# A change to a kernel

A Trainium2 kernel in Tile for eight cores. Each change is traced through the code before it is run; then its result is given, and at the end why.

## The inputs

From the reference program:

~~~python
D_MODEL = 1024
BATCH = 1
SEQ = 512
DEPTH = 1
N_HEADS = 8
HEAD_DIM = 64
ATTN_WIDTH = N_HEADS * HEAD_DIM
Q_BLOCK = 128
CONV_WIDTH = D_MODEL // 2
CONV_KERNEL = 31
N_EXPERTS = 32
TOP_K = 4
D_EXPERT = D_MODEL
SWIGLU_LIMIT = 7.0
SWIGLU_ALPHA = 1.702
MOE_BLOCK = 128
RMS_EPS = 1e-5
LN_EPS = 1e-5
N_MOD = 6
COL_SIZES = (CONV_WIDTH, CONV_WIDTH,
             ATTN_WIDTH, ATTN_WIDTH, ATTN_WIDTH,
             N_HEADS,
             D_MODEL, D_MODEL)
IN_COLS = sum(COL_SIZES)
kernel_name = "hybrid_conv_fox_moe_block"
_drawn_inputs = setup_float32
def setup_float32(seed: int = 0) -> dict:
    key = jax.random.key(0)
    ks = jax.random.split(key, 24)
    f32 = jnp.float32
    L, D = DEPTH, D_MODEL
    def nrm(k, shape, fan_in, mult=1.0):
        return jax.random.normal(k, shape, f32) * (mult * fan_in ** -0.5)
    return {
        "x": jax.random.normal(ks[0], (BATCH, SEQ, D), f32),
        "c": jax.random.normal(ks[1], (BATCH, D), f32),
        "w_ada": nrm(ks[2], (L, D, N_MOD * D), D, 0.5),
        "b_ada": 0.02 * jax.random.normal(ks[3], (L, N_MOD * D), f32),
        "norm1_g": 1.0 + 0.05 * jax.random.normal(ks[4], (L, D), f32),
        "w_in": nrm(ks[5], (L, D, IN_COLS), D),
        "b_forget": jax.random.uniform(ks[6], (L, N_HEADS), f32, 1.0, 4.0),
        "conv_w": nrm(ks[7], (L, CONV_KERNEL, CONV_WIDTH), CONV_KERNEL),
        "conv_b": 0.02 * jax.random.normal(ks[8], (L, CONV_WIDTH), f32),
        "conv_ln_g": 1.0 + 0.05 * jax.random.normal(ks[9], (L, CONV_WIDTH), f32),
        "conv_ln_b": 0.02 * jax.random.normal(ks[10], (L, CONV_WIDTH), f32),
        "w_conv_out": nrm(ks[11], (L, CONV_WIDTH, D), CONV_WIDTH),
        "w_attn_out": nrm(ks[12], (L, ATTN_WIDTH, D), ATTN_WIDTH),
        "w_out": nrm(ks[13], (L, D, D), D),
        "norm2_g": 1.0 + 0.05 * jax.random.normal(ks[14], (L, D), f32),
        "w_router": nrm(ks[15], (L, D, N_EXPERTS), D),
        "b_router": 0.01 * jax.random.normal(ks[16], (L, N_EXPERTS), f32),
        "w_exp_in": nrm(ks[17], (L, N_EXPERTS, D, 2 * D_EXPERT), D),
        "b_exp_in": 0.02 * jax.random.normal(ks[18], (L, N_EXPERTS, 2 * D_EXPERT), f32),
        "w_exp_out": nrm(ks[19], (L, N_EXPERTS, D_EXPERT, D), D_EXPERT),
        "b_exp_out": 0.02 * jax.random.normal(ks[20], (L, N_EXPERTS, D), f32),
        "final_g": 1.0 + 0.05 * jax.random.normal(ks[21], (D,), f32),
    }
def setup_float32(seed=0):
    import zlib
    import numpy as np
    out = dict(_drawn_inputs(seed))
    spreads = {}
    factors = {'norm1_g': 4.135,
     'conv_b': 6.753,
     'conv_ln_g': 5.32,
     'conv_ln_b': 23.459,
     'b_router': 14.196,
     'b_exp_in': 8.0,
     'b_exp_out': 24.911,
     'norm2_g': 3.296}
    for name, (base, spread) in spreads.items():
        noise = np.random.default_rng([zlib.crc32(name.encode()), seed]).standard_normal(out[name].shape)
        drawn = base * np.exp(spread * noise) if base else spread * noise
        out[name] = __import__('jax').numpy.asarray(drawn.astype(out[name].dtype))
    for name, factor in factors.items():
        out[name] = (out[name] * factor).astype(out[name].dtype)
    return out
def setup_inputs():
    return {k: jnp.asarray(v).astype(jnp.bfloat16) for k, v in setup_float32(0).items()}
~~~

## The kernel

This version passes the check below. Parts that the changes do not touch are left out, as marked.

~~~python
import ml_dtypes
import numpy as np
import concourse.bass as bass
from concourse import mybir
BF = mybir.dt.bfloat16
F32 = mybir.dt.float32
AF = mybir.ActivationFunctionType
OP = mybir.AluOpType
AX = mybir.AxisListType
GROUPS = [list(range(8))]
AXES = ("core_a", "core_b", "hbm")
P = 128
DBG = None
WARM1 = 6
SMAX = float(1.0 / (1.0 + np.exp(-1.702 * 7.0)))
def input_shard_spec():
    return {
        "w_ada": (None, None, AXES),
        "b_ada": (None, AXES),
        "b_forget": (None, AXES),
        "conv_w": (None, None, AXES),
        "conv_b": (None, AXES),
        "w_exp_in": (None, AXES, None, None),
        "b_exp_in": (None, AXES, None),
        "w_exp_out": (None, AXES, None, None),
    }
def _constants():
    i = np.arange(P)
    ident = np.eye(P)
    neg = np.where(i[None, :] > i[:, None], -1e30, 0.0)
    tri = (i[:, None] <= i[None, :]).astype(np.float32)
    ones = np.ones((P, P))
    iota = np.broadcast_to((i + 1.0)[None, :], (P, P))
    ident2 = (i[:, None] % 64 == np.arange(64)[None, :]).astype(np.float32)
    sel = (16 * np.arange(4)[None, :, None] + (i % 16)[:, None, None] == np.arange(64)[None, None, :]).reshape(P, 256)
    return np.concatenate([ident, neg, tri, ones, iota, ident2, sel], 1).astype(ml_dtypes.bfloat16)
def kernel(tc, ins, outs):
    nc = tc.nc
    dbg = DBG or (lambda *a: None)
    V, A, T, G, Y = nc.vector, nc.scalar, nc.tensor, nc.gpsimd, nc.sync
# ... lines 41 to 44 left out
    with ExitStack() as st:
        cp = st.enter_context(tc.tile_pool(name="const", bufs=1))
        ps1 = ExitStack()
        ps = ps1.enter_context(tc.tile_pool(name="ps", bufs=8, space=bass.MemoryType.PSUM))
        sched = st.enter_context(tc.manual_schedule())
        wp = st.enter_context(tc.tile_pool(name="wexp", bufs=14))
        stage = ExitStack()
        p1 = stage.enter_context(tc.tile_pool(name="p1", bufs=1))
        def bank(dt=F32):
            return ps.tile([P, 512] if dt == F32 else [P, 1024], dt, tag="b", name="b")
        def chunk(name, dt=BF):
            return wp.tile([P, 4096] if dt == BF else [P, 2048], dt, tag="w", name=name)
        def after(dma, *insts):
            for i in insts:
                tc.add_manual_dep(dma.ins, i.ins.name, mybir.DependencyInfo(mybir.DependencyClass.Sync, mybir.DependencyReason.DATA), reason="queue pacing")
            return dma
        A.preload_act_table_set("natural_log_exp_and_others")
        mTt = cp.tile([P, 8, 6], F32, name="mT")
        rcc = p1.tile([P, 4, 64], BF, name="rcc")
        rca = p1.tile([P, 4, 64], BF, name="rca")
        rg = p1.tile([P, 8, 2, 64], BF, name="rg")
        hall = cp.tile([P, 4, 1024], BF, name="hall")
        gl = cp.tile([P, 4, 4], F32, name="gl")
        ex1 = ExitStack()
        cc = ex1.enter_context(tc.collective(replica_groups=GROUPS, shared_outs=[mTt[:], rcc[:], rca[:], rg[:], hall[:], gl[:]], sems=6))
        def send(i, dst, src, **k):
            inc = cc.remote_dma_broadcast_einops(dst, src, remote_sem=cc.sems[i], **k)
            return lambda: cc.wait_inc(cc.sems[i], inc, acquire=[dst])
        c8 = cp.tile([P, 8], BF, name="c8")
        A.dma_start(out=c8[:], in_=ins["c"][0].rearrange("(k p) -> p k", p=P))
        wada = []
        for h in range(2):
            t = chunk("wada")[:, 0:3072].rearrange("p (k f) -> p k f", k=4)
            Y.dma_start(out=t, in_=ins["w_ada"][0, 512 * h:512 * (h + 1), :].rearrange("(k p) f -> p k f", p=P))
            wada.append(t)
        kc = cp.tile([P, 960], BF, name="kc")
        A.dma_start(out=kc[:], in_=cdram[:, :])
        ident, neg, tri, ones, iota = (kc[:, 128 * j:128 * (j + 1)] for j in range(5))
        ident2 = kc[:, 640:704]
        sel64 = kc[:, 704:960].rearrange("p (q f) -> p q f", q=4)
        xt = chunk("xt").rearrange("p (t d) -> p t d", t=4)
        xr = ins["x"][0].rearrange("(t p) d -> p t d", p=P)
        for t in range(4):
            Y.dma_start(out=xt[:, t], in_=xr[:, t])
        ones32 = cp.tile([P, P], F32, name="ones32")
        G.memset(ones32[:], 1.0)
        bada = cp.tile([P, 6], BF, name="bada")
        G.dma_start(out=bada[:], in_=ins["b_ada"][0].rearrange("(k p) -> p k", p=P))
        vecs = cp.tile([16, P], BF, name="vecs")
        G.dma_start(out=vecs[0:8], in_=ins["norm1_g"][:, :].rearrange("o (k p) -> (o k) p", p=P))
        G.dma_start(out=vecs[8:16], in_=ins["norm2_g"][:, :].rearrange("o (k p) -> (o k) p", p=P))
        cb = p1.tile([64, 1], BF, name="cb")
        G.dma_start(out=cb[:], in_=ins["conv_b"][:, :].rearrange("o p -> p o"))
        bfg = p1.tile([P, 1], BF, name="bfg")
        G.dma_start(out=bfg[:], in_=ins["b_forget"][:, :].to_broadcast([P, 1]))
        lnv = p1.tile([8, P], BF, name="lnv")
        G.dma_start(out=lnv[0:4].rearrange("q (r p) -> q r p", p=16), in_=ins["conv_ln_g"][0].rearrange("(r q p) -> q r p", q=4, p=16))
        G.dma_start(out=lnv[4:8].rearrange("q (r p) -> q r p", p=16), in_=ins["conv_ln_b"][0].rearrange("(r q p) -> q r p", q=4, p=16))
        cwv = p1.tile([16, P], BF, name="cwv")
        G.memset(cwv[:], 0.0)
        cwr = ins["conv_w"][0]
        G.dma_start(out=cwv[0:16, 0:64], in_=cwr[0:31:2, :])
        G.dma_start(out=cwv[0:15, 64:128], in_=cwr[1:31:2, :])
# ... lines 108 to 111 left out
        wzq, wzu, wzv, wzg0 = kf(ck, 0, P), kf(ck, 1024, P), kf(ck, 2048, 65), kf(ck, 2568, P)
        wsq, wsl, wsu, wzg1 = kf(cs_, 0, P), kf(cs_, 1024, P), kf(cs_, 2048, P), kf(cs_, 3072, P)
        wsv, wsg0, wsg1 = kf(cg, 0, 65), kf(cg, 520, P), kf(cg, 1544, P)
        win = ins["w_in"][0].rearrange("(k p) f -> p k f", p=P)
        win_dmas = []
        for t, dst, src, n in ((wzq, 0, 1024, 64), (wzq, 64, 1536, 64), (wzv, 64, 2560, 1), (wzv, 0, 2048, 64), (wzu, 64, 512, 64), (wzu, 0, 0, 64),
                               (wzg0, 0, 2568, 128), (wzg1, 0, 3592, 128)):
            win_dmas.append(Y.dma_start(out=t[:, :, dst:dst + n], in_=win[:, :, bass.ds(pid * n + src, n)]))
        def branch_weights(name):
            t = chunk(name).rearrange("p (q d) -> p q d", q=4)
            d = []
            for q in range(4):
                d.append(Y.dma_start(out=t[:, q], in_=ins[name][0].rearrange("(r q p) d -> q r p d", q=4, p=16)[q]))
            return t, d
# ... lines 126 to 150 left out
        exp_i = iter(exp_d)
        def load(n, *gate):
            for _ in range(n):
                _y, t, src = next(exp_i)
                d = Y.dma_start(out=t, in_=src)
                if gate:
                    after(d, *gate)
        ec = cp.tile([P, 8], F32, name="ec")
        A.activation(ec[:], c8[:], AF.Exp, scale=-1.0)
        V.tensor_scalar(ec[:], ec[:], 1.0, None, OP.add)
        V.reciprocal(ec[:], ec[:])
        V.tensor_tensor(ec[:], ec[:], c8[:], OP.mult)
        sT = cp.tile([P, 8, 2], BF, name="sT")
        V.tensor_copy(sT[:, :, 0], ec[:])
        V.tensor_tensor(sT[:, :, 1], ec[:], sT[:, :, 0], OP.subtract)
        i32 = cp.tile([P, P], F32, name="i32")
# ... lines 167 to 173 left out
        m6 = cp.tile([P, 6], F32, name="m6")
# ... lines 175 to 179 left out
        sh1, sc1, g1, sh2, sc2, g2 = (mT[:, 8 * j:8 * j + 8] for j in range(6))
        def warm(n):
            b = bank()
            for _ in range(n):
                T.matmul(b[:], ident, kc[:, 0:512], start=True, stop=True)
        xT = chunk("xT").rearrange("p (k f) -> p k f", k=8)
        ss = p1.tile([P, 4], F32, name="ss")
        junkA = p1.tile([P, 1024], BF, name="junkA", tag="t1")
        junkV = p1.tile([P, 1024], BF, name="junkV", tag="t2")
        for t in range(4):
            b = bank(BF)
            for k in range(8):
                T.transpose(b[:, 128 * k:128 * (k + 1)], xt[:, t, 128 * k:128 * (k + 1)], ident)
            (A.copy if t in (1, 3) else V.tensor_copy)(xT[:, :, 128 * t:128 * (t + 1)], b[:].rearrange("p (k f) -> p k f", k=8))
            if t in (0, 2):
                A.activation(junkA[:], xt[:, t], AF.Square, accum_out=ss[:, t:t + 1])
            elif t == 1:
                V.scalar_tensor_tensor(junkV[:], xt[:, t], 1.0, xt[:, t], OP.mult, OP.mult, accum_out=ss[:, t:t + 1])
        A.activation(junkA[:], xt[:, 3], AF.Square, accum_out=ss[:, 3:4])
        b = bank(BF)
        T.transpose(b[:, 0:16], vecs[:], ident[0:16, 0:16])
        T.transpose(b[:, 24:40], cwv[:], ident[0:16, 0:16])
        vT = cp.tile([P, 40], F32, name="vT")
        V.tensor_copy(vT[:, 0:16], b[:, 0:16])
        V.tensor_copy(vT[:, 24:40], b[:, 24:40])
        lnT, cwT = vT[:, 16:24], vT[:, 24:40]
        warm(WARM1)
        a1 = cp.tile([P, 8], F32, name="a1")
        V.scalar_tensor_tensor(a1[:], sc1, 1.0, vT[:, 0:8], OP.add, OP.mult)
        a2 = cp.tile([P, 8], F32, name="a2")
        shb = cp.tile([P, 8], BF, name="shb")
        shw = p1.tile([P, 8, P], BF, name="shw", tag="t3")
# ... lines 212 to 217 left out
        rs1 = p1.tile([P, 4], F32, name="rs1")
# ... lines 219 to 221 left out
        dgr = p1.tile([P, 4, P], F32, name="dgr", tag="dgr", bufs=2)
        for t in range(4):
            V.tensor_scalar(dgr[:, t], i32[:], rs1[:, t:t + 1], None, OP.mult)
        for k in range(8):
            V.scalar_tensor_tensor(wsl[:, k], wzq[:, k], a1[:, k:k + 1], wsq[:, k], OP.mult, OP.subtract)
        for k in range(8):
            A.activation(wsu[:, k], wzu[:, k], AF.Copy, scale=a1[:, k:k + 1])
        tri32 = cp.tile([P, P], F32, name="tri32")
        G.tensor_copy(tri32[:], tri)
        vh = p1.tile([P, 4, P], BF, name="vh")
        G.memset(vh[:], 1.0)
        vl = p1.tile([P, 4, P], BF, name="vl")
        G.memset(vl[:], 0.0)
        apad = p1.tile([P, 544], BF, name="apad")
        G.memset(apad[:], 0.0)
        cbf = p1.tile([64, 1], F32, name="cbf")
        G.tensor_copy(cbf[:], cb[:])
        G.tensor_scalar(a2[:], sc2, 1.0, None, OP.add)
        G.tensor_tensor(a2[:], a2[:], vT[:, 8:16], OP.mult)
        wd = p1.tile([P, 16, 64], BF, name="wd")
        zb = cp.tile([P, 4], F32, name="zb")
        nzb = cp.tile([P, 4], F32, name="nzb")
        def zmm(b, w, start, stop):
            for k in range(8):
                T.matmul(b[:], w[:, k], xT[:, k], start=(start and k == 0), stop=(stop and k == 7))
        def zbias(wr_):
            b = bank()
            for k in range(8):
                T.matmul(b[:, 0:1], wr_[:, k], shb[:, k:k + 1], start=(k == 0), stop=(k == 7))
            return b
        bq = bank()
# ... lines 253 to 258 left out
        for t in range(4):
            for k in range(8):
                T.matmul(pv[:, 65 * t:65 * t + 65], xT[:, k, 128 * t:128 * (t + 1)], wsv[:, k], start=(k == 0), stop=(k == 7))
        prs = bank()
        T.matmul(prs[:], ones32[:], dgr[:].rearrange("p t f -> p (t f)"), start=True, stop=True)
        zmm(bq, wsl, False, True)
        rsb = p1.tile([P, 512], F32, name="rsb")
        vb = p1.tile([P, 65], F32, name="vb")
        V.tensor_copy(zb[:, 0:1], b0[:, 0:1])
        V.tensor_copy(vb[:], pvb[:, 0:65])
        V.tensor_add(vb[:, 64:65], vb[:, 64:65], bfg[:])
        vf = p1.tile([P, 4, 65], F32, name="vf")
        for t in range(4):
            V.scalar_tensor_tensor(vf[:, t], pv[:, 65 * t:65 * t + 65], rs1[:, t:t + 1], vb[:], OP.mult, OP.add)
        fa = p1.tile([P, 4], F32, name="fa")
        fl = p1.tile([P, 4], F32, name="fl")
        V.tensor_copy(fl[:].unsqueeze(2), vf[:, :, 64:65])
        A.activation(fa[:], fl[:], AF.Abs)
        A.activation(fa[:], fa[:], AF.Exp, scale=-1.0)
        A.activation(fa[:], fa[:], AF.Ln, bias=1.0)
        ls = p1.tile([P, 4], F32, name="ls")
        V.scalar_tensor_tensor(ls[:], fl[:], 0.0, fa[:], OP.min, OP.subtract)
        A.copy(rsb[:], prs[:])
        pf = bank()
        T.matmul(pf[:, 0:4], tri32[:], ls[:], start=True, stop=False)
        for t in range(1, 4):
            T.matmul(pf[:, t:4], ones32[:], ls[:, 0:4 - t], start=False, stop=(t == 3))
        b1_ = zbias(wzu)
        bu = bank()
        zmm(bu, wsu, True, True)
        for k in range(8):
            A.activation(wsg0[:, k], wzg0[:, k], AF.Copy, scale=a1[:, k:k + 1])
        tq = p1.tile([P, 512], F32, name="zt", tag="zt", bufs=3)
        HI = p1.tile([P, 512], BF, name="HI")
        LO = p1.tile([P, 512], BF, name="LO")
        kh = p1.tile([64, 512], BF, name="kh")
        kl = p1.tile([64, 512], BF, name="kl")
        nf = p1.tile([P, 4], F32, name="nf")
        nf3 = p1.tile([P, 4, 3], BF, name="nf3")
        rem = p1.tile([P, 4], F32, name="rem")
        V.tensor_tensor(tq[:], bq[:], rsb[:], OP.mult)
        A.activation(HI[:], tq[:], AF.Identity, bias=zb[:, 0:1])
        V.tensor_scalar(nf[:], pf[:, 0:4], -8.0, None, OP.mult)
        V.tensor_copy(nf3[:, :, 0], nf[:])
        V.tensor_sub(rem[:], nf[:], nf3[:, :, 0])
        V.tensor_copy(nf3[:, :, 1], rem[:])
        V.tensor_sub(nf3[:, :, 2], rem[:], nf3[:, :, 1])
        G.tensor_copy(vh[:, :, 0:64], vf[:, :, 0:64])
        G.tensor_tensor(vl[:, :, 0:64], vf[:, :, 0:64], vh[:, :, 0:64], OP.subtract)
        G.tensor_tensor(wd[:], ident2.unsqueeze(1).to_broadcast([P, 16, 64]), cwT.unsqueeze(2).to_broadcast([P, 16, 64]), OP.mult)
        bf_ = bank(BF)
        for t in range(4):
            T.transpose(bf_[0:3, 128 * t:128 * (t + 1)], nf3[:, t, :], ident)
        fr = p1.tile([3, 512], BF, name="fr")
        V.scalar_tensor_tensor(LO[:], tq[:], zb[:, 0:1], HI[:], OP.add, OP.subtract)
        A.copy(fr[:], bf_[0:3, 0:512])
        V.tensor_copy(kh[:], HI[64:128])
        V.tensor_copy(kl[:], LO[64:128])
        V.tensor_copy(zb[:, 1:2], b1_[:, 0:1])
        V.tensor_scalar(nzb[:, 1:2], b1_[:, 0:1], -1.0, None, OP.mult)
        tu = p1.tile([P, 512], F32, name="zt", tag="zt", bufs=3)
        V.tensor_tensor(tu[:], bu[:], rsb[:], OP.mult)
        for k in range(8):
            G.tensor_scalar(wsg1[:, k], wzg1[:, k], a1[:, k:k + 1], None, OP.mult)
        sg = p1.tile([P, 512], F32, name="sg", tag="t4")
        A.activation(sg[64:128], tu[64:128], AF.Exp, scale=-1.0, bias=nzb[64:128, 1:2])
        A.activation(sg[64:128], sg[64:128], AF.Ln, bias=1.0)
        A.activation(sg[0:64], sg[64:128], AF.Exp, scale=-1.0)
        brb = p1.tile([64, 32], BF, name="brb")
        G.dma_start(out=brb[:], in_=ins["b_router"][:, :].to_broadcast([64, 32]))
        wr = p1.tile([P, 8, 32], BF, name="wr")
        G.dma_start(out=wr[:], in_=ins["w_router"][0].rearrange("(k p) f -> p k f", p=P))
        b2 = p1.tile([32, 1024], BF, name="b2")
        G.dma_start(out=b2[:], in_=ins["b_exp_out"][0])
        rowsel = cp.tile([P, 4, P], BF, name="rowsel")
        for e in range(4):
            G.tensor_copy(rowsel[:, e], ident[:, 32 * e:32 * e + 1].to_broadcast([P, P]))
        fgb = cp.tile([64, 1024], BF, name="fgb")
        G.dma_start(out=fgb[:], in_=ins["final_g"][:].unsqueeze(0).to_broadcast([64, 1024]))
        b1 = cp.tile([P, 2048], BF, name="b1")
        G.memset(b1[:], 0.0)
        for e in range(4):
            G.dma_start(out=b1[32 * e:32 * e + 1], in_=ins["b_exp_in"][0, e:e + 1, :])
        sh2r = p1.tile([64, 1024], F32, name="sh2r", tag="t6")
        def rows(src, dst, m):
            out = []
            for h in range(2):
                dg = p1.tile([P, 4, P], F32, name="dg", tag="dgr", bufs=2)
                for k in range(4):
                    G.tensor_scalar(dg[:, k], i32[:], src[:, 4 * h + k:4 * h + k + 1], None, OP.mult)
                out.append((dg, dst, m, h))
            return out
        def rows_mm(r):
            for dg, dst, m, h in r:
                b = bank()
                T.matmul(b[0:m, :], ones32[:, 0:m], dg[:].rearrange("p k f -> p (k f)"), start=True, stop=True)
                A.copy(dst[0:m, 512 * h:512 * (h + 1)], b[0:m, :])
        rsh = rows(sh2, sh2r, 64)
        sbs, pes = [], []
        for i in range(4):
            n = 128 * (i + 1)
            q0 = slice(128 * i, n)
            sb = bank()
            T.matmul(sb[:, 0:n], HI[0:64, q0], kh[:, 0:n], start=True, stop=False)
            T.matmul(sb[:, 0:n], LO[0:64, q0], kh[:, 0:n], start=False, stop=False)
            T.matmul(sb[:, 0:n], HI[0:64, q0], kl[:, 0:n], start=False, stop=False)
            T.matmul(sb[:, 128 * i:n], ident, neg, start=False, stop=False)
            T.matmul(sb[:, 0:n], ones[0:3, :], fr[:, 0:n], start=False, stop=True)
            sbs.append(sb)
        nm = p1.tile([P, 4], F32, name="nm")
        for i in range(4):
# ... lines 370 to 372 left out
            pe = p1.tile([P, 512], BF, name=f"pe{i}", tag=f"pe{i}")
            A.activation(pe[:, 0:n], sbs[i][:, 0:n], AF.Exp, bias=nm[:, i:i + 1], scale=0.125)
            pes.append(pe)
            if i == 1:
                V.scalar_tensor_tensor(apad[0:64, 30:542], tu[0:64], zb[0:64, 1:2], sg[0:64], OP.add, OP.mult)
                V.tensor_copy(apad[64:128, 29:541], apad[0:64, 30:542])
        b2_ = zbias(wzg0)
        V.tensor_scalar(nzb[:, 2:3], b2_[:, 0:1], -1.0, None, OP.mult)
        bg0 = bank()
        zmm(bg0, wsg0, True, True)
        pat = bank()
        ptbs = []
        for i in range(4):
            n = 128 * (i + 1)
            pt = bank(BF)
            for kb in range(i + 1):
                T.transpose(pt[:, 128 * kb:128 * (kb + 1)], pes[i][:, 128 * kb:128 * (kb + 1)], ident)
            ptb = p1.tile([P, 512], BF, name=f"ptb{i}", tag=f"ptb{i}")
            V.tensor_copy(ptb[:, 0:n], pt[:, 0:n])
            ptbs.append(ptb)
        pc = bank()
        for m in range(16):
            T.matmul(pc[0:64, :], wd[:, m], apad[:, 2 * m:2 * m + 512], start=(m == 0), stop=(m == 15))
        for i in range(4):
            q0 = slice(128 * i, 128 * (i + 1))
            for kb in range(i + 1):
                T.matmul(pat[:, q0], vh[:, kb, :], ptbs[i][:, 128 * kb:128 * (kb + 1)], start=(kb == 0), stop=False)
            for kb in range(i + 1):
                T.matmul(pat[:, q0], vl[:, kb, :], ptbs[i][:, 128 * kb:128 * (kb + 1)], start=False, stop=(kb == i))
        b3_ = zbias(wzg1)
        bg1 = bank()
        zmm(bg1, wsg1, True, True)
        sndc = p1.tile([64, 8, 64], BF, name="sndc")
        snda = p1.tile([64, 8, 64], BF, name="snda")
        isc = V.tensor_scalar(sndc[:], pc[0:64, :].rearrange("p (s f) -> p s f", s=8), cbf[:], None, OP.add)
        rcp = p1.tile([64, 512], F32, name="rcp", tag="t5")
        A.activation(rcp[:], pat[64:128, :], AF.Ln)
        A.activation(rcp[:], rcp[:], AF.Exp, scale=-1.0)
        isa = V.tensor_tensor(snda[:].rearrange("p s f -> p (s f)"), pat[0:64, :], rcp[:], OP.mult)
        dbg("sndc", sndc)
        dbg("snda", snda)
        sgt = p1.tile([P, 8, 2, 64], BF, name="sgt")
        V.tensor_scalar(nzb[:, 3:4], b3_[:, 0:1], -1.0, None, OP.mult)
        for w, bg in ((0, bg0), (1, bg1)):
            tg = p1.tile([P, 512], F32, name="zt", tag="zt", bufs=3)
            V.tensor_tensor(tg[:], bg[:], rsb[:], OP.mult)
            A.activation(tg[:], tg[:], AF.Exp, scale=-1.0, bias=nzb[:, 2 + w:3 + w])
            A.activation(tg[:], tg[:], AF.Ln, bias=1.0)
            A.activation(sgt[:, :, w, :], tg[:].rearrange("p (s f) -> p s f", s=8), AF.Exp, scale=-1.0)
        b = bank(BF)
        T.transpose(b[:, 0:8], lnv[:], ident[0:8, 0:8])
        V.tensor_copy(vT[:, 16:24], b[:, 0:8])
        load(1)
        load(3, isa)
        wc = send(1, rcc[:], sndc[:], rearrange="R (q p) S f -> S (R p) q f", sizes={"q": 4})
        wa = send(2, rca[:], snda[:], rearrange="R (q p) S f -> S (R p) q f", sizes={"q": 4})
        wc()
        wa()
        send(3, rg[:], sgt[:], rearrange="R p S g f -> S p R g f")()
        rows_mm(rsh)
# ... lines 433 to 435 left out
        mu = p1.tile([P, 64], F32, name="mu")
        V.tensor_scalar(mu[:], pmu[:, 0:64], 1.0 / 512, None, OP.mult)
        cen = p1.tile([P, 4, 64], F32, name="cen", tag="ptb0")
        V.tensor_tensor(cen[:], rcc[:], mu[:].unsqueeze(1).to_broadcast([P, 4, 64]), OP.subtract)
        sq = p1.tile([P, 4, 64], BF, name="sq")
        A.activation(sq[:], cen[:], AF.Square)
        for r in range(4):
            T.matmul(pmu[:, 64:128], ones, sq[:, r, :], start=(r == 0), stop=(r == 3))
        pao = bank()
# ... lines 445 to 447 left out
        g2b = cp.tile([P, 1024], F32, name="g2b")
        rg2 = rows(g2, g2b, P)
        V.tensor_tensor(cen[:], cen[:], lnT[:, 0:4].unsqueeze(2).to_broadcast([P, 4, 64]), OP.mult)
        rl = p1.tile([P, 64], F32, name="rl")
        V.tensor_scalar(rl[:], pmu[:, 64:128], 1.0 / 512, 1e-5, OP.mult, OP.add)
        A.activation(rl[:], rl[:], AF.Ln)
        A.activation(rl[:], rl[:], AF.Exp, scale=-0.5)
        V.tensor_tensor(cen[:], cen[:], rl[:].unsqueeze(1).to_broadcast([P, 4, 64]), OP.mult)
        V.tensor_tensor(cen[:], cen[:], lnT[:, 4:8].unsqueeze(2).to_broadcast([P, 4, 64]), OP.add)
        el = p1.tile([P, 4, 64], F32, name="el", tag="ptb1")
# ... lines 458 to 460 left out
        act = p1.tile([P, 4, 64], BF, name="act")
        V.tensor_tensor(act[:], el[:], cen[:], OP.mult)
        wr32 = p1.tile([P, 8, 32], F32, name="wr32")
        G.tensor_copy(wr32[:], wr[:])
        wra = p1.tile([P, 8, 32], F32, name="wra")
        G.tensor_tensor(wra[:], wr32[:], a2[:].unsqueeze(2).to_broadcast([P, 8, 32]), OP.mult)
        shr = p1.tile([P, 8, 64], F32, name="shr", tag="dgr", bufs=2)
        G.tensor_copy(shr[:], sh2.unsqueeze(2).to_broadcast([P, 8, 64]))
        xoT = p1.tile([P, 8, 64], F32, name="xoT")
        G.tensor_copy(xoT[:], xT[:, :, bass.ds(gpid * 64, 64)])
        ga2 = p1.tile([P, 8], F32, name="ga2")
        G.tensor_tensor(ga2[:], g1, a2[:], OP.mult)
        xa = p1.tile([P, 8, 64], F32, name="xa", tag="t5")
        G.tensor_tensor(xa[:], xoT[:], a2[:].unsqueeze(2).to_broadcast([P, 8, 64]), OP.mult)
        rows_mm(rg2)
        pco = bank()
# ... lines 477 to 482 left out
        m1 = p1.tile([P, 8, 64], F32, name="m1", tag="t1")
        m2 = p1.tile([P, 8, 64], F32, name="m2", tag="t2")
        mix = p1.tile([P, 8, 64], BF, name="mix", tag="pe0")
# ... lines 486 to 489 left out
        lb = p1.tile([64, 32], F32, name="lb")
        V.tensor_add(lb[:], plb[0:64, 0:32], brb[:])
        x2 = p1.tile([P, 8, 64], F32, name="x2", tag="t4")
        ub = p1.tile([P, 8, 64], BF, name="ub", tag="pe1")
        sq2 = p1.tile([P, 8, 64], BF, name="sq2", tag="pe2")
# ... lines 495 to 510 left out
        r2 = p1.tile([64, 1], F32, name="r2")
# ... lines 512 to 514 left out
        h2s = p1.tile([64, 1024], BF, name="h2s")
# ... lines 516 to 520 left out
        lg = p1.tile([64, 32], F32, name="lg")
        V.scalar_tensor_tensor(lg[:], pl[0:64, 0:32], r2[:], lb[:], OP.mult, OP.add)
        m8 = p1.tile([64, 8], F32, name="m8")
        V.max(m8[:], lg[:])
        nmx = p1.tile([64, 1], F32, name="nmx")
        V.tensor_scalar(nmx[:], m8[:, 0:1], -1.0, None, OP.mult)
        eg = p1.tile([64, 32], F32, name="egt")
        A.activation(eg[:], lg[:], AF.Exp, bias=nmx[:])
        A.preload_act_table_set("sigmoid_and_others")
        gs = p1.tile([64, 1], F32, name="gs")
        V.scalar_tensor_tensor(eg[:], lg[:], m8[:, 3:4], eg[:], OP.is_ge, OP.mult, accum_out=gs[:])
        V.reciprocal(gs[:], gs[:])
        gate = cp.tile([64, 32], F32, name="gate")
        igate = V.tensor_scalar(gate[:], eg[:], gs[:], None, OP.mult)
        load(2, igate)
        load(18)
        dbg("gate", gate)
        wgl = send(5, gl[:], gate[:], rearrange="R (q p) (S e) -> S (R p) q e", sizes={"q": 4, "e": 4})
        wh()
        wgl()
        ex1.close()
        x2t = cp.tile([64, 1024], F32, name="x2t")
        x2hl = cp.tile([64, 2, 1024], BF, name="x2hl")
        b = bank()
        T.transpose(b[0:32, 0:64], gate[:], i32[0:64, 0:64])
        gT = p1.tile([32, 64], BF, name="gT")
        V.tensor_copy(gT[:], b[0:32, 0:64])
# ... lines 548 to 558 left out
        ph = st.enter_context(tc.tile_pool(name="ph", bufs=1, space=bass.MemoryType.PSUM, reuse_waits="tile"))
        ps = st.enter_context(tc.tile_pool(name="ps2", bufs=2, space=bass.MemoryType.PSUM, reuse_waits="tile"))
        held = []
        for i in range(6):
            b = ph.tile([P, 512], F32, name=f"held{i}")
            T.matmul(b[:], ident, kc[:, 0:512], start=True, stop=True)
            held.append(b)
        mp = st.enter_context(tc.tile_pool(name="moe", bufs=1, reuse_waits="tile"))
        ind = mp.tile([P, 16], BF, name="ind")
# ... lines 568 to 575 left out
        cnt = mp.tile([1, 8], mybir.dt.int32, name="cnt")
        V.tensor_scalar(cnt[0:1, 0:4], pk[0:1, 0:4], 1.0, 128.0, OP.max, OP.min)
        pos = mp.tile([P, 4, 4], F32, name="pos")
# ... lines 579 to 581 left out
        yp = mp.tile([P, 4, 1024], BF, name="yp")
        ysum = mp.tile([P, 4, 1024], BF, name="ysum")
        def shapes():
            for e in range(4):
                n = nc.values_load(cnt[0:1, e:e + 1], engines=[mybir.EngineType.PE], min_val=1, max_val=128)
                T.move_shape([T.shape_register(e)], [[(1, n)]])
        def dyn(ap, e):
            return ap.shape_from_register(T.shape_register(e))
        def gather(e):
            cut = (lambda a: dyn(a, e)) if e else (lambda a: a)
            S = mp.tile([P, 4, P], BF, name="S", tag="S", bufs=2)
            Sg = mp.tile([P, 4, P], BF, name="Sg", tag="Sg", bufs=2)
# ... lines 594 to 597 left out
            xg = mp.tile([P, 8, P], BF, name="xg", tag="xg", bufs=2)
# ... lines 599 to 607 left out
        def expert(e, between):
            Sg = sgs[e]
            xg = xgs[e]
            hm = mp.tile([P, 8, P], BF, name="hm", tag="hm", bufs=2)
            for h in range(2):
# ... lines 613 to 621 left out
                sg_ = mp.tile([P, 512], F32, name="sg_", tag="sg_", bufs=2)
                A.activation(sg_[:], pg[:], AF.Sigmoid, scale=1.702)
                gm = mp.tile([P, 512], F32, name="gm", tag="gm", bufs=2)
                V.tensor_scalar(gm[:], pg[:], 7.0, None, OP.min)
                V.scalar_tensor_tensor(gm[:], sg_[:], SMAX, gm[:], OP.min, OP.mult)
                um = mp.tile([P, 512], F32, name="um", tag="um", bufs=2)
# ... lines 628 to 632 left out
            sT_ = mp.tile([P, 4, P], BF, name=f"ST{e}")
# ... lines 634 to 636 left out
            yb = mp.tile([P, 1024], BF, name=f"yb{e}")
# ... lines 638 to 643 left out
            ybs.append(yb)
        def combine(dst, es, extra=None):
            for c in range(2):
                cs = slice(512 * c, 512 * (c + 1))
# ... lines 648 to 675 left out
        s3 = mp.tile([64, 2], F32, name="s3")
        jk = mp.tile([64, 1024], BF, name="jk")
# ... lines 678 to 681 left out
        s4 = mp.tile([64, 1], F32, name="s4")
# ... lines 683 to 686 left out
        ob = mp.tile([64, 1024], BF, name="ob")
# ... lines 688 to 698 left out
~~~

## The check

Each version is built for the chip and then run in the instruction-level simulator with its race detector on. The run must end, and the outputs must be finite and agree with the reference within bounds. A version can fail by a data race, a semaphore race, a deadlock, NaN or inf, wrong values, a read of memory that it has not written, or a refusal by the build. The simulator fills memory that was never written with NaN and refuses most reads of bytes that still belong to an earlier tile. Tile gives a tile its slot at its first write; tiles of one tag take their slots in the order in which the code first writes them, while other ready work may be reordered; a deadlock over slots is found when the kernel is built.

## Change 1, to the kernel above

~~~diff
--- before.py
+++ after.py
@@ -72,6 +72,8 @@
             return lambda: cc.wait_inc(cc.sems[i], inc, acquire=[dst])
         c8 = cp.tile([P, 8], BF, name="c8")
         A.dma_start(out=c8[:], in_=ins["c"][0].rearrange("(k p) -> p k", p=P))
+        bada = cp.tile([P, 6], BF, name="bada")
+        A.dma_start(out=bada[:], in_=ins["b_ada"][0].rearrange("(k p) -> p k", p=P))
         wada = []
         for h in range(2):
             t = chunk("wada")[:, 0:3072].rearrange("p (k f) -> p k f", k=4)
@@ -88,8 +90,6 @@
             Y.dma_start(out=xt[:, t], in_=xr[:, t])
         ones32 = cp.tile([P, P], F32, name="ones32")
         G.memset(ones32[:], 1.0)
-        bada = cp.tile([P, 6], BF, name="bada")
-        G.dma_start(out=bada[:], in_=ins["b_ada"][0].rearrange("(k p) -> p k", p=P))
         vecs = cp.tile([16, P], BF, name="vecs")
         G.dma_start(out=vecs[0:8], in_=ins["norm1_g"][:, :].rearrange("o (k p) -> (o k) p", p=P))
         G.dma_start(out=vecs[8:16], in_=ins["norm2_g"][:, :].rearrange("o (k p) -> (o k) p", p=P))
@@ -155,6 +155,19 @@
                 d = Y.dma_start(out=t, in_=src)
                 if gate:
                     after(d, *gate)
+        vh = p1.tile([P, 4, P], BF, name="vh")
+        G.memset(vh[:], 1.0)
+        vl = p1.tile([P, 4, P], BF, name="vl")
+        G.memset(vl[:], 0.0)
+        apad = p1.tile([P, 544], BF, name="apad")
+        G.memset(apad[:], 0.0)
+        b1 = cp.tile([P, 2048], BF, name="b1")
+        G.memset(b1[:], 0.0)
+        tri32 = cp.tile([P, P], F32, name="tri32")
+        G.tensor_copy(tri32[:], tri)
+        rowsel = cp.tile([P, 4, P], BF, name="rowsel")
+        for e in range(4):
+            G.tensor_copy(rowsel[:, e], ident[:, 32 * e:32 * e + 1].to_broadcast([P, P]))
         ec = cp.tile([P, 8], F32, name="ec")
         A.activation(ec[:], c8[:], AF.Exp, scale=-1.0)
         V.tensor_scalar(ec[:], ec[:], 1.0, None, OP.add)
@@ -191,11 +204,12 @@
             for k in range(8):
                 T.transpose(b[:, 128 * k:128 * (k + 1)], xt[:, t, 128 * k:128 * (k + 1)], ident)
             (A.copy if t in (1, 3) else V.tensor_copy)(xT[:, :, 128 * t:128 * (t + 1)], b[:].rearrange("p (k f) -> p k f", k=8))
-            if t in (0, 2):
+            if t == 0:
                 A.activation(junkA[:], xt[:, t], AF.Square, accum_out=ss[:, t:t + 1])
             elif t == 1:
                 V.scalar_tensor_tensor(junkV[:], xt[:, t], 1.0, xt[:, t], OP.mult, OP.mult, accum_out=ss[:, t:t + 1])
-        A.activation(junkA[:], xt[:, 3], AF.Square, accum_out=ss[:, 3:4])
+        for t in (2, 3):
+            A.activation(junkA[:], xt[:, t], AF.Square, accum_out=ss[:, t:t + 1])
         b = bank(BF)
         T.transpose(b[:, 0:16], vecs[:], ident[0:16, 0:16])
         T.transpose(b[:, 24:40], cwv[:], ident[0:16, 0:16])
@@ -226,19 +240,22 @@
             V.scalar_tensor_tensor(wsl[:, k], wzq[:, k], a1[:, k:k + 1], wsq[:, k], OP.mult, OP.subtract)
         for k in range(8):
             A.activation(wsu[:, k], wzu[:, k], AF.Copy, scale=a1[:, k:k + 1])
-        tri32 = cp.tile([P, P], F32, name="tri32")
-        G.tensor_copy(tri32[:], tri)
-        vh = p1.tile([P, 4, P], BF, name="vh")
-        G.memset(vh[:], 1.0)
-        vl = p1.tile([P, 4, P], BF, name="vl")
-        G.memset(vl[:], 0.0)
-        apad = p1.tile([P, 544], BF, name="apad")
-        G.memset(apad[:], 0.0)
-        cbf = p1.tile([64, 1], F32, name="cbf")
-        G.tensor_copy(cbf[:], cb[:])
         G.tensor_scalar(a2[:], sc2, 1.0, None, OP.add)
         G.tensor_tensor(a2[:], a2[:], vT[:, 8:16], OP.mult)
         wd = p1.tile([P, 16, 64], BF, name="wd")
+        G.tensor_tensor(wd[:], ident2.unsqueeze(1).to_broadcast([P, 16, 64]), cwT.unsqueeze(2).to_broadcast([P, 16, 64]), OP.mult)
+        cbf = p1.tile([64, 1], F32, name="cbf")
+        G.tensor_copy(cbf[:], cb[:])
+        brb = p1.tile([64, 32], BF, name="brb")
+        G.dma_start(out=brb[:], in_=ins["b_router"][:, :].to_broadcast([64, 32]))
+        wr = p1.tile([P, 8, 32], BF, name="wr")
+        G.dma_start(out=wr[:], in_=ins["w_router"][0].rearrange("(k p) f -> p k f", p=P))
+        b2 = p1.tile([32, 1024], BF, name="b2")
+        G.dma_start(out=b2[:], in_=ins["b_exp_out"][0])
+        fgb = cp.tile([64, 1024], BF, name="fgb")
+        G.dma_start(out=fgb[:], in_=ins["final_g"][:].unsqueeze(0).to_broadcast([64, 1024]))
+        for e in range(4):
+            G.dma_start(out=b1[32 * e:32 * e + 1], in_=ins["b_exp_in"][0, e:e + 1, :])
         zb = cp.tile([P, 4], F32, name="zb")
         nzb = cp.tile([P, 4], F32, name="nzb")
         def zmm(b, w, start, stop):
@@ -263,6 +280,9 @@
         T.matmul(prs[:], ones32[:], dgr[:].rearrange("p t f -> p (t f)"), start=True, stop=True)
         zmm(bq, wsl, False, True)
         rsb = p1.tile([P, 512], F32, name="rsb")
+        A.copy(rsb[:], prs[:])
+        for k in range(4):
+            V.tensor_scalar(wsg0[:, k], wzg0[:, k], a1[:, k:k + 1], None, OP.mult)
         vb = p1.tile([P, 65], F32, name="vb")
         V.tensor_copy(zb[:, 0:1], b0[:, 0:1])
         V.tensor_copy(vb[:], pvb[:, 0:65])
@@ -276,84 +296,45 @@
         A.activation(fa[:], fl[:], AF.Abs)
         A.activation(fa[:], fa[:], AF.Exp, scale=-1.0)
         A.activation(fa[:], fa[:], AF.Ln, bias=1.0)
-        ls = p1.tile([P, 4], F32, name="ls")
-        V.scalar_tensor_tensor(ls[:], fl[:], 0.0, fa[:], OP.min, OP.subtract)
-        A.copy(rsb[:], prs[:])
-        pf = bank()
-        T.matmul(pf[:, 0:4], tri32[:], ls[:], start=True, stop=False)
-        for t in range(1, 4):
-            T.matmul(pf[:, t:4], ones32[:], ls[:, 0:4 - t], start=False, stop=(t == 3))
-        b1_ = zbias(wzu)
-        bu = bank()
-        zmm(bu, wsu, True, True)
-        for k in range(8):
-            A.activation(wsg0[:, k], wzg0[:, k], AF.Copy, scale=a1[:, k:k + 1])
-        tq = p1.tile([P, 512], F32, name="zt", tag="zt", bufs=3)
+        tq = p1.tile([P, 512], F32, name="zt", tag="zt", bufs=4)
         HI = p1.tile([P, 512], BF, name="HI")
         LO = p1.tile([P, 512], BF, name="LO")
         kh = p1.tile([64, 512], BF, name="kh")
         kl = p1.tile([64, 512], BF, name="kl")
+        V.tensor_tensor(tq[:], bq[:], rsb[:], OP.mult)
+        A.activation(HI[:], tq[:], AF.Identity, bias=zb[:, 0:1])
+        ls = p1.tile([P, 4], F32, name="ls")
+        V.scalar_tensor_tensor(ls[:], fl[:], 0.0, fa[:], OP.min, OP.subtract)
+        b1_ = zbias(wzu)
+        bu = bank()
+        for k in range(8):
+            T.matmul(bu[:], wsu[:, k], xT[:, k], start=(k == 0), stop=(k == 7))
+            if k == 4:
+                pf = bank()
+                T.matmul(pf[:, 0:4], tri32[:], ls[:], start=True, stop=False)
+                for t in range(1, 4):
+                    T.matmul(pf[:, t:4], ones32[:], ls[:, 0:4 - t], start=False, stop=(t == 3))
         nf = p1.tile([P, 4], F32, name="nf")
         nf3 = p1.tile([P, 4, 3], BF, name="nf3")
         rem = p1.tile([P, 4], F32, name="rem")
-        V.tensor_tensor(tq[:], bq[:], rsb[:], OP.mult)
-        A.activation(HI[:], tq[:], AF.Identity, bias=zb[:, 0:1])
+        V.scalar_tensor_tensor(LO[:], tq[:], zb[:, 0:1], HI[:], OP.add, OP.subtract)
+        V.tensor_copy(kh[:], HI[64:128])
+        V.tensor_copy(kl[:], LO[64:128])
         V.tensor_scalar(nf[:], pf[:, 0:4], -8.0, None, OP.mult)
         V.tensor_copy(nf3[:, :, 0], nf[:])
         V.tensor_sub(rem[:], nf[:], nf3[:, :, 0])
         V.tensor_copy(nf3[:, :, 1], rem[:])
         V.tensor_sub(nf3[:, :, 2], rem[:], nf3[:, :, 1])
+        V.tensor_copy(zb[:, 1:2], b1_[:, 0:1])
+        V.tensor_scalar(nzb[:, 1:2], b1_[:, 0:1], -1.0, None, OP.mult)
+        tu = p1.tile([P, 512], F32, name="zt", tag="zt", bufs=4)
+        V.tensor_tensor(tu[:], bu[:], rsb[:], OP.mult)
+        for k in range(4, 8):
+            A.activation(wsg0[:, k], wzg0[:, k], AF.Copy, scale=a1[:, k:k + 1])
         G.tensor_copy(vh[:, :, 0:64], vf[:, :, 0:64])
         G.tensor_tensor(vl[:, :, 0:64], vf[:, :, 0:64], vh[:, :, 0:64], OP.subtract)
-        G.tensor_tensor(wd[:], ident2.unsqueeze(1).to_broadcast([P, 16, 64]), cwT.unsqueeze(2).to_broadcast([P, 16, 64]), OP.mult)
-        bf_ = bank(BF)
-        for t in range(4):
-            T.transpose(bf_[0:3, 128 * t:128 * (t + 1)], nf3[:, t, :], ident)
-        fr = p1.tile([3, 512], BF, name="fr")
-        V.scalar_tensor_tensor(LO[:], tq[:], zb[:, 0:1], HI[:], OP.add, OP.subtract)
-        A.copy(fr[:], bf_[0:3, 0:512])
-        V.tensor_copy(kh[:], HI[64:128])
-        V.tensor_copy(kl[:], LO[64:128])
-        V.tensor_copy(zb[:, 1:2], b1_[:, 0:1])
-        V.tensor_scalar(nzb[:, 1:2], b1_[:, 0:1], -1.0, None, OP.mult)
-        tu = p1.tile([P, 512], F32, name="zt", tag="zt", bufs=3)
-        V.tensor_tensor(tu[:], bu[:], rsb[:], OP.mult)
         for k in range(8):
             G.tensor_scalar(wsg1[:, k], wzg1[:, k], a1[:, k:k + 1], None, OP.mult)
-        sg = p1.tile([P, 512], F32, name="sg", tag="t4")
-        A.activation(sg[64:128], tu[64:128], AF.Exp, scale=-1.0, bias=nzb[64:128, 1:2])
-        A.activation(sg[64:128], sg[64:128], AF.Ln, bias=1.0)
-        A.activation(sg[0:64], sg[64:128], AF.Exp, scale=-1.0)
-        brb = p1.tile([64, 32], BF, name="brb")
-        G.dma_start(out=brb[:], in_=ins["b_router"][:, :].to_broadcast([64, 32]))
-        wr = p1.tile([P, 8, 32], BF, name="wr")
-        G.dma_start(out=wr[:], in_=ins["w_router"][0].rearrange("(k p) f -> p k f", p=P))
-        b2 = p1.tile([32, 1024], BF, name="b2")
-        G.dma_start(out=b2[:], in_=ins["b_exp_out"][0])
-        rowsel = cp.tile([P, 4, P], BF, name="rowsel")
-        for e in range(4):
-            G.tensor_copy(rowsel[:, e], ident[:, 32 * e:32 * e + 1].to_broadcast([P, P]))
-        fgb = cp.tile([64, 1024], BF, name="fgb")
-        G.dma_start(out=fgb[:], in_=ins["final_g"][:].unsqueeze(0).to_broadcast([64, 1024]))
-        b1 = cp.tile([P, 2048], BF, name="b1")
-        G.memset(b1[:], 0.0)
-        for e in range(4):
-            G.dma_start(out=b1[32 * e:32 * e + 1], in_=ins["b_exp_in"][0, e:e + 1, :])
-        sh2r = p1.tile([64, 1024], F32, name="sh2r", tag="t6")
-        def rows(src, dst, m):
-            out = []
-            for h in range(2):
-                dg = p1.tile([P, 4, P], F32, name="dg", tag="dgr", bufs=2)
-                for k in range(4):
-                    G.tensor_scalar(dg[:, k], i32[:], src[:, 4 * h + k:4 * h + k + 1], None, OP.mult)
-                out.append((dg, dst, m, h))
-            return out
-        def rows_mm(r):
-            for dg, dst, m, h in r:
-                b = bank()
-                T.matmul(b[0:m, :], ones32[:, 0:m], dg[:].rearrange("p k f -> p (k f)"), start=True, stop=True)
-                A.copy(dst[0:m, 512 * h:512 * (h + 1)], b[0:m, :])
-        rsh = rows(sh2, sh2r, 64)
         sbs, pes = [], []
         for i in range(4):
             n = 128 * (i + 1)
@@ -363,8 +344,18 @@
             T.matmul(sb[:, 0:n], LO[0:64, q0], kh[:, 0:n], start=False, stop=False)
             T.matmul(sb[:, 0:n], HI[0:64, q0], kl[:, 0:n], start=False, stop=False)
             T.matmul(sb[:, 128 * i:n], ident, neg, start=False, stop=False)
+            if i == 0:
+                bf_ = bank(BF)
+                for t in range(4):
+                    T.transpose(bf_[0:3, 128 * t:128 * (t + 1)], nf3[:, t, :], ident)
+                fr = p1.tile([3, 512], BF, name="fr")
+                A.copy(fr[:], bf_[0:3, 0:512])
             T.matmul(sb[:, 0:n], ones[0:3, :], fr[:, 0:n], start=False, stop=True)
             sbs.append(sb)
+        sg = p1.tile([P, 512], F32, name="sg", tag="t4")
+        A.activation(sg[64:128], tu[64:128], AF.Exp, scale=-1.0, bias=nzb[64:128, 1:2])
+        A.activation(sg[64:128], sg[64:128], AF.Ln, bias=1.0)
+        A.activation(sg[0:64], sg[64:128], AF.Exp, scale=-1.0)
         nm = p1.tile([P, 4], F32, name="nm")
         for i in range(4):
             n = 128 * (i + 1)
@@ -377,9 +368,23 @@
                 V.scalar_tensor_tensor(apad[0:64, 30:542], tu[0:64], zb[0:64, 1:2], sg[0:64], OP.add, OP.mult)
                 V.tensor_copy(apad[64:128, 29:541], apad[0:64, 30:542])
         b2_ = zbias(wzg0)
-        V.tensor_scalar(nzb[:, 2:3], b2_[:, 0:1], -1.0, None, OP.mult)
         bg0 = bank()
         zmm(bg0, wsg0, True, True)
+        sgt = p1.tile([P, 8, 2, 64], BF, name="sgt")
+        def gate_chain(w, bz, bg):
+            V.tensor_scalar(nzb[:, 2 + w:3 + w], bz[:, 0:1], -1.0, None, OP.mult)
+            tg = p1.tile([P, 512], F32, name="zt", tag="zt", bufs=4)
+            V.tensor_tensor(tg[:], bg[:], rsb[:], OP.mult)
+            A.activation(tg[:], tg[:], AF.Exp, scale=-1.0, bias=nzb[:, 2 + w:3 + w])
+            A.activation(tg[:], tg[:], AF.Ln, bias=1.0)
+            A.activation(sgt[:, :, w, :], tg[:].rearrange("p (s f) -> p s f", s=8), AF.Exp, scale=-1.0)
+        gate_chain(0, b2_, bg0)
+        pc = bank()
+        for m in range(16):
+            T.matmul(pc[0:64, :], wd[:, m], apad[:, 2 * m:2 * m + 512], start=(m == 0), stop=(m == 15))
+        sndc = p1.tile([64, 8, 64], BF, name="sndc")
+        snda = p1.tile([64, 8, 64], BF, name="snda")
+        isc = V.tensor_scalar(sndc[:], pc[0:64, :].rearrange("p (s f) -> p s f", s=8), cbf[:], None, OP.add)
         pat = bank()
         ptbs = []
         for i in range(4):
@@ -390,46 +395,48 @@
             ptb = p1.tile([P, 512], BF, name=f"ptb{i}", tag=f"ptb{i}")
             V.tensor_copy(ptb[:, 0:n], pt[:, 0:n])
             ptbs.append(ptb)
-        pc = bank()
-        for m in range(16):
-            T.matmul(pc[0:64, :], wd[:, m], apad[:, 2 * m:2 * m + 512], start=(m == 0), stop=(m == 15))
+        b3_ = zbias(wzg1)
         for i in range(4):
             q0 = slice(128 * i, 128 * (i + 1))
             for kb in range(i + 1):
                 T.matmul(pat[:, q0], vh[:, kb, :], ptbs[i][:, 128 * kb:128 * (kb + 1)], start=(kb == 0), stop=False)
             for kb in range(i + 1):
                 T.matmul(pat[:, q0], vl[:, kb, :], ptbs[i][:, 128 * kb:128 * (kb + 1)], start=False, stop=(kb == i))
-        b3_ = zbias(wzg1)
         bg1 = bank()
         zmm(bg1, wsg1, True, True)
-        sndc = p1.tile([64, 8, 64], BF, name="sndc")
-        snda = p1.tile([64, 8, 64], BF, name="snda")
-        isc = V.tensor_scalar(sndc[:], pc[0:64, :].rearrange("p (s f) -> p s f", s=8), cbf[:], None, OP.add)
         rcp = p1.tile([64, 512], F32, name="rcp", tag="t5")
         A.activation(rcp[:], pat[64:128, :], AF.Ln)
         A.activation(rcp[:], rcp[:], AF.Exp, scale=-1.0)
         isa = V.tensor_tensor(snda[:].rearrange("p s f -> p (s f)"), pat[0:64, :], rcp[:], OP.mult)
         dbg("sndc", sndc)
         dbg("snda", snda)
-        sgt = p1.tile([P, 8, 2, 64], BF, name="sgt")
-        V.tensor_scalar(nzb[:, 3:4], b3_[:, 0:1], -1.0, None, OP.mult)
-        for w, bg in ((0, bg0), (1, bg1)):
-            tg = p1.tile([P, 512], F32, name="zt", tag="zt", bufs=3)
-            V.tensor_tensor(tg[:], bg[:], rsb[:], OP.mult)
-            A.activation(tg[:], tg[:], AF.Exp, scale=-1.0, bias=nzb[:, 2 + w:3 + w])
-            A.activation(tg[:], tg[:], AF.Ln, bias=1.0)
-            A.activation(sgt[:, :, w, :], tg[:].rearrange("p (s f) -> p s f", s=8), AF.Exp, scale=-1.0)
+        gate_chain(1, b3_, bg1)
         b = bank(BF)
         T.transpose(b[:, 0:8], lnv[:], ident[0:8, 0:8])
         V.tensor_copy(vT[:, 16:24], b[:, 0:8])
-        load(1)
-        load(3, isa)
+        sh2r = p1.tile([64, 1024], F32, name="sh2r", tag="t6")
+        def rows(eng, src, dst, m):
+            out = []
+            for h in range(2):
+                dg = p1.tile([P, 4, P], F32, name="dg", tag="dgr", bufs=2)
+                for k in range(4):
+                    eng.tensor_scalar(dg[:, k], i32[:], src[:, 4 * h + k:4 * h + k + 1], None, OP.mult)
+                out.append((dg, dst, m, h))
+            return out
+        def rows_mm(r):
+            for dg, dst, m, h in r:
+                b = bank()
+                T.matmul(b[0:m, :], ones32[:, 0:m], dg[:].rearrange("p k f -> p (k f)"), start=True, stop=True)
+                A.copy(dst[0:m, 512 * h:512 * (h + 1)], b[0:m, :])
+        rsh = rows(G, sh2, sh2r, 64)
+        load(1, isc)
+        load(1, isa)
         wc = send(1, rcc[:], sndc[:], rearrange="R (q p) S f -> S (R p) q f", sizes={"q": 4})
+        wc()
         wa = send(2, rca[:], snda[:], rearrange="R (q p) S f -> S (R p) q f", sizes={"q": 4})
-        wc()
         wa()
-        send(3, rg[:], sgt[:], rearrange="R p S g f -> S p R g f")()
-        rows_mm(rsh)
+        wgt = send(3, rg[:], sgt[:], rearrange="R p S g f -> S p R g f")
+        wgt()
         pmu = bank()
         for r in range(4):
             T.matmul(pmu[:, 0:64], ones, rcc[:, r, :], start=(r == 0), stop=(r == 3))
@@ -441,12 +448,11 @@
         A.activation(sq[:], cen[:], AF.Square)
         for r in range(4):
             T.matmul(pmu[:, 64:128], ones, sq[:, r, :], start=(r == 0), stop=(r == 3))
+        rows_mm(rsh)
         pao = bank()
         for d in range(8):
             for r in range(4):
                 T.matmul(pao[:, 64 * d:64 * (d + 1)], wat[:, r, 128 * d:128 * (d + 1)], rca[:, r, :], start=(r == 0), stop=(r == 3))
-        g2b = cp.tile([P, 1024], F32, name="g2b")
-        rg2 = rows(g2, g2b, P)
         V.tensor_tensor(cen[:], cen[:], lnT[:, 0:4].unsqueeze(2).to_broadcast([P, 4, 64]), OP.mult)
         rl = p1.tile([P, 64], F32, name="rl")
         V.tensor_scalar(rl[:], pmu[:, 64:128], 1.0 / 512, 1e-5, OP.mult, OP.add)
@@ -472,7 +478,6 @@
         G.tensor_tensor(ga2[:], g1, a2[:], OP.mult)
         xa = p1.tile([P, 8, 64], F32, name="xa", tag="t5")
         G.tensor_tensor(xa[:], xoT[:], a2[:].unsqueeze(2).to_broadcast([P, 8, 64]), OP.mult)
-        rows_mm(rg2)
         pco = bank()
         for d in range(8):
             for r in range(4):
@@ -539,6 +544,8 @@
         wh()
         wgl()
         ex1.close()
+        g2b = cp.tile([P, 1024], F32, name="g2b")
+        rows_mm(rows(V, g2, g2b, P))
         x2t = cp.tile([64, 1024], F32, name="x2t")
         x2hl = cp.tile([64, 2, 1024], BF, name="x2hl")
         b = bank()
~~~

### Trace

1. Hunks in order.
- `bada` is loaded on A's queue instead of G's.
- `vh`, `vl`, `apad`, `b1` memsets, `tri32` and `rowsel` copies move up on G.
- The Square of x block 2 moves out of the transpose loop, into `for t in (2, 3)`.
- `wd`, `cbf` and the small G DMAs (`brb`, `wr`, `b2`, `fgb`, `b1` rows) move up.
- `A.copy(rsb...)` moves up. `wsg0` is split: k 0..3 on V, k 4..7 on A.
- Tag `zt` goes from 3 to 4 buffers. `pf` goes inside the `bu` loop at k == 4.
- `bf_` and `fr` go inside the first score block; `sg` comes after the scores.
- `gate_chain` replaces the two-trip gate loop, and its w = 0 call is early; `pc` and `isc` precede the transposes; `b3_` precedes `pat`.
- `rows` gains an engine operand. Loads become `load(1, isc)`, `load(1, isa)`. Each of sends 1, 2, 3 is followed by its wait.
- `rows_mm(rsh)` moves after the variance matmuls; `g2b` moves after `ex1.close()`.

2. Early G work. `G.tensor_copy(tri32[:], tri)` and the `rowsel` copies read `kc`, written by `A.dma_start(out=kc[:], in_=cdram[:, :])` higher up. `G.memset(b1[:], 0.0)` precedes the four row DMAs in the text and overlaps their bytes, so Tile tracks the dependency. `wd` reads `cwT`, which is `vT[:, 24:40]`; `V.tensor_copy(vT[:, 24:40], b[:, 24:40])` stands earlier. All operands are SBUF, legal for G. Closed.

3. Squares. `junkA` is written three times on A and nothing printed reads it. `ss` columns 0, 2, 3 come from A and column 1 from V, so all four are written before `rs1`. The lines forming `rs1` are left out but stand later.

4. `wsg0`: V writes k 0..3 and A writes k 4..7, covering eight slices once, from `wzg0` and `a1`. Both precede `zmm(bg0, wsg0, True, True)`. `wsg0` occupies elements 520 to 1543 of `cg`, apart from `wsv` (0 to 519) and `wsg1` (1544 up). Closed.

5. Does `pf` inside `bu`'s accumulation damage it? The Trainium skill's PSUM page says a first matmul clears bits over its own 2 KiB bank and quadrants only. `pf = bank()` is a separate bank from `bu`. PE waits at k = 4 for `ls`, which V computes after `tq`; `tq` needs `bq` (earlier on PE) and `rsb` (A, after `prs`). `fa` on A precedes HI. Nothing here needs `bu`'s later matmuls, so there is no cycle.

6. `bf_` in block i = 0: PE has issued four matmuls into `sb0`, then four transposes into another bank, then needs `fr`. V makes `nf3` before `tu`; A's queue has `wsg0` k 4..7, then the `fr` copy, and only then `sg`, which waits for `tu`. The last matmul of block 0 waits for A's copy only. Blocks 1 to 3 reuse `fr`. Closed.

7. PSUM slots, eight, by first write: the printed bq, pv, prs, b1_, bu, pf, with b0 and pvb, then sb0, bf_, sb1, sb2, sb3, b2_, bg0, pc, pt0..pt3, b3_, pat, bg1. bq's slot comes free after `tq`; bu's after `tu`; pf's after `nf`; sb0's after pe0; bf_'s after `fr`; those of b2_ and bg0 once they are read in `gate_chain(0, ...)`. Each releasing read precedes the waiting write's own consumers on V and A. `pc` needs `apad`, completed by V at i == 1. No cycle appears.

8. Tag `zt`: tq, tu, tg(0), tg(1) fill four slots, each once. Growth is 2048 bytes per partition; the total cannot be formed. Tag `dgr`, two slots: dgr, rsh 0, rsh 1, shr, g2 0, g2 1. shr waits for the first `rows_mm(rsh)` matmul, which is behind `pmu` matmuls needing `rcc` and `sq`; neither needs shr. The g2 tiles come after shr's text. `p1` is still open there, as `gT = p1.tile(...)` follows. `g2b` is written before the later combine code; whether an omitted earlier line reads it is not visible.

9. Sends: semaphores 1, 2, 3 stay distinct; each wait follows its own send and every core runs the same order. `snda` and `sgt` are computed before all three sends. Closed.

10. Loads. Each `load(n, ...)` takes n items by `next(exp_i)` and issues one `Y.dma_start(out=t, in_=src)` each. The old printed calls are 1 + 3 + 2 + 18 = 24. The new ones are 1 + 1 + 2 + 18 = 22, since `load(2, igate)` and `load(18)` lie between hunks and are unchanged.

11. How many are needed? Each core holds 32 / 8 = 4 experts. `w_exp_in` per expert is 1024 x 2048 = 2,097,152 elements; a chunk is 128 x 4096 = 524,288, so four chunks. `w_exp_out` is 1024 x 1024, so two chunks. That is 6 x 4 = 24 chunks, equal to the old total exactly. The construction of `exp_d` is left out, but any further omitted `load` beyond 24 would have exhausted a 24-item iterator in the passing code.

12. Is there another line that makes up two loads? The diff adds none: no hunk changes the `igate` loads, and the iterator is advanced only inside `load`. If items are one chunk each, items 22 and 23 of 0..23 are never transferred. By order these belong to the last expert, presumably its output projection. The body of `expert` is left out, but all four experts must use their weights for the result, and that code is unchanged.

13. What do those matmuls meet? Their tiles get no first write, hence no slot or data. With 14 buffers under tag `w`, any place they were given would hold an earlier chunk or nothing. That is a read of unwritten bytes before it is a NaN downstream. A build refusal of a never-written tile is the alternative form; wrong values are unlikely given the check on stale bytes.

14. Weighing: slot order, semaphores and moved G work all close. The missing two expert loads are certain on every schedule, under the one-chunk-per-item count that matches 24 exactly. The forecast is a read of weight tiles that were never written.

Verdict before the run: it reads memory that it has not written, or goes out of bounds (chance of passing: 5 in 100).

### Result

The version was refused by the build.

~~~text
ValueError: Not enough space for pool "p1" with 65.96875 kb per partition, max_allocated=0 in MemoryType.SB. There was 64.375 kb per partition left
Pool allocated at kernel.py:62
~~~

## Trying a fix

The message says that pool `p1` needs 65.96875 kb per partition where 64.375 kb is left, 1.59375 kb too much. The change adds no tile to `p1`; it only moves them, and raises tag `zt` from `bufs=3` to `bufs=4`. One `zt` tile is 512 F32 values, 2 kb, so with three buffers the pool needs 63.96875 kb. The fault is `bufs=4` on `tq`, `tu` and `tg`; all three share the tag, so all three must go back. The last gate tile can take the slot of `tq`, whose readers `HI` and `LO` come much earlier. A second slip, from steps 10 to 13, is mended as well: the printed loads fell from 24 to 22, which likely leaves two expert chunks unwritten. `load(3, isa)` restores the count at its old place.

~~~diff
--- before.py
+++ after.py
@@ -297,5 +297,5 @@
         A.activation(fa[:], fa[:], AF.Exp, scale=-1.0)
         A.activation(fa[:], fa[:], AF.Ln, bias=1.0)
-        tq = p1.tile([P, 512], F32, name="zt", tag="zt", bufs=4)
+        tq = p1.tile([P, 512], F32, name="zt", tag="zt", bufs=3)
         HI = p1.tile([P, 512], BF, name="HI")
         LO = p1.tile([P, 512], BF, name="LO")
@@ -328,5 +328,5 @@
         V.tensor_copy(zb[:, 1:2], b1_[:, 0:1])
         V.tensor_scalar(nzb[:, 1:2], b1_[:, 0:1], -1.0, None, OP.mult)
-        tu = p1.tile([P, 512], F32, name="zt", tag="zt", bufs=4)
+        tu = p1.tile([P, 512], F32, name="zt", tag="zt", bufs=3)
         V.tensor_tensor(tu[:], bu[:], rsb[:], OP.mult)
         for k in range(4, 8):
@@ -374,5 +374,5 @@
         def gate_chain(w, bz, bg):
             V.tensor_scalar(nzb[:, 2 + w:3 + w], bz[:, 0:1], -1.0, None, OP.mult)
-            tg = p1.tile([P, 512], F32, name="zt", tag="zt", bufs=4)
+            tg = p1.tile([P, 512], F32, name="zt", tag="zt", bufs=3)
             V.tensor_tensor(tg[:], bg[:], rsb[:], OP.mult)
             A.activation(tg[:], tg[:], AF.Exp, scale=-1.0, bias=nzb[:, 2 + w:3 + w])
@@ -431,5 +431,5 @@
         rsh = rows(G, sh2, sh2r, 64)
         load(1, isc)
-        load(1, isa)
+        load(3, isa)
         wc = send(1, rcc[:], sndc[:], rearrange="R (q p) S f -> S (R p) q f", sizes={"q": 4})
         wc()
~~~

The pool comes to 63.96875 kb and fits with 0.40625 kb to spare. The fourth `zt` tile waits only for `HI` and `LO`, which precede the scores, so the reuse adds no cycle. The loads take 24 items again, in the old order. The remaining risk is a fault in the reordered PSUM banks or in left-out lines that use `g2b`, which this refusal would have hidden. A pass is likely. Chance of passing: 82 in 100.

The patched version passed the check.

The pass confirms the space repair: with three `zt` buffers `p1` is placed, and their reuse passes the check, though the patched version was not run on a chip. The patch cures that fault and gives up the fourth buffer and the smaller `load(1, isa)`. The load hunk was tried only together with it, so the second slip stays unproven: it rests on the left-out contents of `exp_d`.

## Why change 1 failed

An SBUF pool's whole per-partition demand must fit what is left when the pool is placed, and every buffer of a tag counts in it at the size of the tag's largest tile. The refusal applies this rule. Before the change `bufs=3` protected these lines, with 416 bytes to spare.

The likely second fault has its own rule: every chunk that a matmul reads must be written first, an expert chunk by its load.

The trace in hindsight. Step 8 went wrong: "Growth is 2048 bytes per partition; the total cannot be formed." It can. The printed `p1` tiles, padded to 32 bytes, with one size per tag and its buffers counted, sum to 67,552 bytes. `wexp` takes 14 x 8,192 = 114,688 bytes and the printed `const` tiles 32,224. Of 208 KiB, which the Trainium skill's SBUF page gives as about the usable size, at most 66,080 bytes remain, already too little.

Steps 10 to 12 count correctly: 22 items drawn against 24 before. That second fault is likely but was never run by itself, since the failing version was not built, and step 13's form of failure is unproven. The patched version draws 1 + 3 + 2 + 18 = 24 items again. Step 14 ranked this fault first, although a refusal at pool placement comes before any read. Step 1 is wrong on one small point: `cbf` does not move up but below the `a2` and `wd` operations, which has no part in the refusal.

To carry over. When a change raises `bufs` on an SBUF tag, or adds or widens a tile, add up that pool and the pools open with it in bytes, taking the largest tile per tag times its buffers, even if the growth is only 2 KiB. When gated loads are regrouped over one iterator, recount the items drawn.
